# A change to a kernel

A Trainium2 kernel in Tile. Each change is traced through the code before it is run; then its result is given, and at the end why.

## The inputs

From the reference program:

~~~python
D_MODEL = 1024
BATCH = 1
SEQ = 256
DEPTH = 2
MEM_LEN = 256
HEAD_DIM = 64
LRU_WIDTH = 256
LRU_BLOCKS = 4
LRU_BLOCK = LRU_WIDTH // LRU_BLOCKS
CONV_WIDTH = 4
LRU_C = 8.0
FOX_HEADS = 8
FOX_WIDTH = FOX_HEADS * HEAD_DIM
RET_HEADS = 4
RET_WIDTH = RET_HEADS * HEAD_DIM
MIX_WIDTH = LRU_WIDTH + FOX_WIDTH + RET_WIDTH
SPLIT_SIZES = (LRU_WIDTH, LRU_WIDTH, FOX_WIDTH, FOX_WIDTH, FOX_WIDTH, FOX_HEADS, RET_WIDTH, RET_WIDTH, RET_WIDTH, RET_WIDTH)
IN_WIDTH = sum(SPLIT_SIZES)
CROSS_HEADS = 4
CROSS_HEAD_DIM = D_MODEL // CROSS_HEADS
D_FF = ((8 * D_MODEL + 3 * 256 - 1) // (3 * 256)) * 256
Q_BLOCK = 128
RET_CHUNK = 128
ROPE_THETA = 10000.0
EPS = 1e-6
NSA_HEADS = 8
NSA_KV_HEADS = 2
CMP_LEN = 32
CMP_STRIDE = 16
CMP_HIDDEN = 256
SLC_LEN = 64
SLC_TOPN = 16
NSA_WINDOW = 512
FORCE_SCORE = 1e4
SB_HEADS = 4
SWA_HEADS = 4
SWA_KV_HEADS = 2
SWA_WINDOW = 128
NUM_BUCKETS = 32
MAX_DISTANCE = 128
N_BIAS_HEADS = NSA_HEADS + SWA_HEADS
D_FF_2 = 2816
NORM_EPS = 1e-6
def setup_inputs(seed=0):
    out = dict(first_inputs(seed))
    for name, value in second_inputs(seed + 1).items():
        if name != "x":
            out[name + "_2"] = value
    return out
def setup_inputs(seed=0):
    import zlib
    import numpy as np
    out = dict(_drawn_inputs(seed))
    spreads = {}
    factors = {'post_mix_g': 2.709,
     'b_rg': 8.0,
     'b_ig': 8.0,
     'pre_cross_g': 3.152,
     'post_cross_g': 2.76,
     'pre_ffn_g': 2.673,
     'post_ffn_g': 3.909,
     'ffn1_norm_2': 8.0,
     'mix_norm_2': 8.0,
     'nsa_q_norm_2': 8.0,
     'nsa_k_norm_2': 8.0,
     'nsa_cmp_k_w1_2': 2.901,
     'nsa_cmp_k_w2_2': 2.865,
     'swa_q_norm_2': 8.0,
     'swa_k_norm_2': 8.0,
     'swa_sinks_2': 42.338,
     'ffn2_norm_2': 8.0}
    for name, (base, spread) in spreads.items():
        noise = np.random.default_rng([zlib.crc32(name.encode()), seed]).standard_normal(out[name].shape)
        drawn = base * np.exp(spread * noise) if base else spread * noise
        out[name] = __import__('jax').numpy.asarray(drawn.astype(out[name].dtype))
    for name, factor in factors.items():
        out[name] = (out[name] * factor).astype(out[name].dtype)
    return out
~~~

## The kernel

This version passes the check below. Parts that the changes do not touch are left out, as marked.

~~~python
import math
from contextlib import ExitStack
import concourse.bass as bass
import concourse.tile as tile
from concourse import mybir
from concourse._compat import with_exitstack
F32 = mybir.dt.float32
F32R = mybir.dt.float32r
BF16 = mybir.dt.bfloat16
I32 = mybir.dt.int32
AF = mybir.ActivationFunctionType
ALU = mybir.AluOpType
# ... lines 13 to 34 left out
GAIN = {"cross": 36, "ffn": 44, "ffn1": 52, "ffn2": 60}
# ... lines 36 to 41 stand in the diff
        self.raw_pool = ctx.enter_context(tc.tile_pool(name="w_raw", bufs=NRAW))
        self.pool = ctx.enter_context(tc.tile_pool(name="w_split", bufs=NPIECE))
# ... lines 44 to 49 stand in the diff
            a = min(a_chunk, k1 - k)
            ci = len(self.chunks)
            self.chunks.append((ap[k * P : (k + a) * P, c0:c1].rearrange("(a p) n -> p a n", p=P), a, b))
            for j in range(0, a, a_piece):
                n = min(a_piece, a - j)
                self.pieces.append([ci, j, n, b, split, j + n >= a, None, list(range(k + j, k + j + n)), gain])
    def start(self, n):
        self.raw = {}
        for _ in range(n):
# ... lines 59 to 63 left out
        t = self.raw_pool.tile([P, CHUNK], F32, tag="raw", name=f"raw{self.loaded}")
        v = t[:, : a * b].rearrange("p (a n) -> p a n", a=a)
        self.nc.sync.dma_start(v, ap)
        self.raw[self.loaded] = v
        self.loaded += 1
    def _make_upto(self, n):
        nc = self.nc
        n = min(n, len(self.pieces))
        while self.made < n:
            p = self.pieces[self.made]
            ci, j, a, b, split, last = p[:6]
            if ci >= self.loaded:
# ... lines 76 to 81 stand in the diff
                    flat = raw.rearrange("p a n -> p (a n)")
                    nc.scalar.copy(hi[:, : a * b], flat)
                    nc.vector.tensor_sub(lo[:, : a * b], flat, hi[:, : a * b].bitcast(F32))
                else:
                    for i, kt in enumerate(p[7]):
                        g, cs = p[8][:, kt : kt + 1], slice(i * b, (i + 1) * b)
# ... lines 88 to 93 stand in the diff
                    self._load()
# ... lines 95 to 97 left out
            self.made += 1
    def take(self):
        i = self.taken
# ... lines 101 to 106 stand in the diff
        self._make_upto(n if self.limit is None else min(n, self.limit))
    def ahead(self):
        self._make_upto(self.done_n + NPIECE)
    def allow(self, n, full=False):
        self.limit = None if n is None else self.made + n
# ... lines 112 to 115 left out
    def done(self, i):
# ... lines 117 to 122 left out
        p[6] = None
# ... lines 124 to 130 stand in the diff
    ctx.enter_context(tc.manual_schedule())
    count = [0]
    def nm(s):
        count[0] += 1
        return f"{s}_{count[0]}"
# ... lines 136 to 142 left out
    ps_aux = ctx.enter_context(tc.tile_pool(name="ps_aux", bufs=2, space=PSUM))
# ... lines 144 to 148 left out
        return ps_aux.tile([P, 512], F32, tag="aux", name=nm("aux"))
# ... lines 150 to 156 left out
        return Split(hi, lo)
# ... lines 158 to 191 stand in the diff
            pump(force=True)
    def need(T, kt, t):
        while (kt, t) not in T.ready:
            assert pump(force=True), f"nothing makes k tile {kt} of token tile {t}"
    def drain():
        while pump(force=True):
            pass
# ... lines 199 to 202 left out
    def mm_nat(dst, T, t, piece, first, last):
        hi, lo, kts, _ = piece
        b = hi.shape[2]
        for j, kt in enumerate(kts):
            need(T, kt, t)
            xs = slice(t * P, (t + 1) * P)
            for c in range(0, b, 512):
                e = min(c + 512, b)
                mm3(dst(t, c, e), T.hi[:, kt, xs], T.lo[:, kt, xs], hi[:, j, c:e], lo[:, j, c:e],
                    first and j == 0, last and j == len(kts) - 1)
    def nat_blocks(T, blocks, skew=0, after=None):
# ... lines 214 to 219 left out
        for i, n, mk, cb, st in seq:
# ... lines 221 to 223 left out
        def run(item, piece, t):
            i, n, cb, st = item
# ... lines 226 to 230 left out
        held = []
# ... lines 232 to 253 left out
    def stat_block(T, npieces, ncb, cb, dst=None):
        a = dst if dst is not None else acc()
        for i in range(npieces):
            piece = W.take()
            hi, lo, kts, idx = piece
            for j, kt in enumerate(kts):
                need(T, kt, 0)
                need(T, kt, 1)
                for c in range(ncb):
                    ps = a[:, c * S : (c + 1) * S]
                    cs = slice(c * P, (c + 1) * P)
                    first, last = i == 0 and j == 0, i == npieces - 1 and j == len(kts) - 1
# ... lines 266 to 274 left out
        for _ in gen:
            pass
    def out_rows(kt_of, npieces, tail, chain, n_fill=0, both=False, head=0, late=None):
        accs = (acc(), acc())
        dst = lambda t, c, e: accs[t][:, c:e]
        held = []
        def get(i):
            hi, lo, kts, idx = W.take()
            T, base = kt_of(kts[0])
            return T, (hi, lo, [k - base for k in kts], idx), i == 0, i == npieces - 1
# ... lines 285 to 362 left out
    def bcast_row(pool, row, n, tag, bufs=None):
# ... lines 364 to 385 left out
    def to_T(T, src, t, kt0, n, later=False):
# ... lines 387 to 400 left out
    class Norm:
        def __init__(self, g_row, T=None):
            self.g = None if g_row is None else gain(g_row)
            self.T = split_T() if T is None else T
            self.h, self.r = {}, {}
# ... lines 406 to 432 left out
    class Chain:
        def __init__(self, post_row, scale, make_next):
            self.post = None if post_row is None else gain(post_row)
            self.scale = scale
            self.next = make_next()
# ... lines 438 to 461 left out
    def ffn(norm, chain_maker, n_fill):
        T = norm.T
        with tc.tile_pool(name=nm("ffn"), bufs=2) as fp:
# ... lines 465 to 468 left out
            def gate_done(a):
                hold["g"] = []
                for t in (0, 1):
# ... lines 472 to 474 left out
                    hold["g"].append(s)
            def up_done(c0, n):
                def f(a):
                    g = hold["g"]
                    ns = []
                    for t in (0, 1):
                        y = g[t]
# ... lines 482 to 491 stand in the diff
# ... lines 492 to 502 left out
            out_rows(lambda k: (A, 0), FF // P, 4 if n_fill or chain.post is None else 5, chain, n_fill)
        return chain.next
# ... lines 505 to 552 left out
    def mixer1(l, T, cos, sin, next_maker):
        with tc.tile_pool(name=nm("mix1"), bufs=2) as mp:
# ... lines 555 to 598 left out
            def fox():
                st, nbs = {}, {}
# ... lines 601 to 605 left out
                def scores(h):
                    b, r = h // 2, (h % 2) * 64
                    nb = nbs.pop(h)
# ... lines 609 to 612 left out
                    softmax_rows(st, h, ps, nb, sums[:, :, h])
                def softmax_rows(st, h, ps, nb, sum_):
                    sc = mp.tile([P, 384], F32, tag="sc", name=nm("sc"))
                    pr = sc
                    for t, (c0, c1) in enumerate(((0, P), (P, 384))):
                        ngm = sm(1, "ngm")
                        nc.vector.tensor_tensor_reduce(sc[:, c0:c1], ps[:, c0:c1], nb[:, c0:c1], -1.0, 1e38, ALU.add, ALU.min, ngm)
                        nc.scalar.activation(pr[:, c0:c1], sc[:, c0:c1], AF.Exp, bias=ngm, scale=-1.0, accum_out=sum_[:, t : t + 1])
                    st[h] = pr
                load_nb(0)
                yield
# ... lines 624 to 629 stand in the diff
                           fv[:, :, h * 64 : h * 64 + 64])
                        if h % 4 == 3:
# ... lines 632 to 634 left out
# ... lines 635 to 651 stand in the diff
            lys = one([P, 2, S], "lys")
            def lxly_done(a):
# ... lines 654 to 656 left out
                side(lru())
            def lru():
                big = lambda tag: mp.tile([P, 2, S], F32, tag=tag, name=nm(tag), bufs=1)
# ... lines 660 to 672 stand in the diff
# ... lines 673 to 676 left out
                for b in (0, 1):
                    nc.scalar.activation(av[:, b, :], thr[:, b, :], AF.Exp, scale=sp4n[:, b : b + 1], bias=sp4n[:, b : b + 1])
# ... lines 679 to 693 stand in the diff
# ... lines 694 to 699 left out
                for kt in (0, 1):
                    for t in (0, 1):
                        M.ready.add((kt, t))
# ... lines 703 to 705 left out
            def rqk_done(a):
# ... lines 707 to 717 left out
                side(ret())
            def load_decay(h):
                t = mp.tile([P, S], F32, tag="dec", name=nm("dec"))
                o = C128["decay"][0] + h * S
# ... lines 722 to 728 stand in the diff
# ... lines 729 to 733 left out
                st = {}
                for i in range(4 + 2):
                    if i < 3:
                        decays.append(load_decay(i + 1))
                    if i >= 2:
# ... lines 739 to 746 stand in the diff
# ... lines 747 to 752 left out
                        decay = decays.pop(0)
                        nc.vector.tensor_tensor(w[:, 0:2, :], ps[:, : 2 * P].rearrange("p (a q) -> p a q", a=2),
# ... lines 755 to 761 stand in the diff
# ... lines 762 to 764 left out
# ... lines 765 to 779 stand in the diff
# ... lines 780 to 786 left out
            side(forget(fps))
            stat_block(T, 4, 4, lambda a: nc.vector.tensor_copy(fkT.rearrange("p c q -> p (c q)"), a))
            stat_block(T, 4, 4, lambda a: nc.scalar.activation(fqT.rearrange("p c q -> p (c q)"), a, AF.Copy, scale=0.125))
            side(fox())
# ... lines 791 to 820 left out
    def fill_steps(n):
# ... lines 822 to 824 left out
        for l, kind, c in todo:
            a = acc()
            for i in (0, 1):
                hi, lo, kts, idx = W.take()
                for j, kt in enumerate(kts):
# ... lines 830 to 833 left out
                    first, last = i == 0 and j == 0, i == 1 and j == len(kts) - 1
                    for b in (0, 1):
                        bs = slice(b * P, (b + 1) * P)
                        if kind == "k":
# ... lines 838 to 840 left out
                            mm(ps, lo[:, j, bs], MT.hi[:, kt, :], start=False, stop=last and b == 1)
                        else:
                            mm3(a[:, b * 512 : b * 512 + S], MT.hi[:, kt, bs], MT.lo[:, kt, bs], hi[:, j, :], lo[:, j, :], first, last)
# ... lines 844 to 853 left out
    kvd = {(l, kind): dpool.tile([4, P, 512], F32, tag=f"kv{l}{kind}", name=nm("kvd")) for l in range(DEPTH) for kind in ("k", "v")}
    def memory_norm():
        n = Norm(I["mem_norm_g"], mem["T"])
        for t in (0, 1):
            src = gpool.tile([P, D], F32, tag="h", name=nm("mem"))
            nc.sync.dma_start(src, I["mem"][0, t * P : (t + 1) * P, :])
            for _ in range(3):
# ... lines 861 to 867 stand in the diff
    def cross(l, norm, next_maker):
        T = norm.T
        with tc.tile_pool(name=nm("cross"), bufs=2) as mp:
            def load_kv(h):
                out_ = []
                for kind in ("k", "v"):
                    t = mp.tile([P, 2, S], F32, tag=f"m{kind}", name=nm(f"m{kind}"))
                    nc.scalar.dma_start(t.rearrange("p b n -> p (b n)"), kvd[l, kind][h])
                    out_.append(t)
                return out_
            kv = {0: load_kv(0)}
            bias = (bias_rows, bias_squares)[l](mp)
# ... lines 880 to 886 stand in the diff
                ps = aux()
                for t in (0, 1):
                    for c in (0, 1):
                        mm(ps[:, t * S : (t + 1) * S], qT[:, c, t * P : (t + 1) * P], kT[:, c, :], start=c == 0, stop=c == 1)
                ngm, sums = sm(2, "ngm"), sm(2, "csum")
                nc.vector.tensor_reduce(ngm, ps.rearrange("p (t k) -> p t k", t=2), axis=AX.X, op=ALU.max, negate=True)
                for t in (0, 1):
                    nc.vector.tensor_scalar(ngm[:, t : t + 1], ngm[:, t : t + 1], norm.r[t], None, op0=ALU.mult)
                pr = mp.tile([P, 2, S], F32, tag="cpr", name=nm("cpr"))
                for t in (0, 1):
                    nc.scalar.activation(pr[:, t, :], ps[:, t * S : (t + 1) * S], AF.Exp, bias=ngm[:, t : t + 1], scale=norm.r[t], accum_out=sums[:, t : t + 1])
                ri = sm(2, "cri")
# ... lines 899 to 912 stand in the diff
                        mm(ob[:, d * S : (d + 1) * S], v[:, c, d * P : (d + 1) * P], pt[:, c, :], start=c == 0, stop=c == 1)
                ov = ob.rearrange("p (d q) -> p d q", d=2)
                put(O.hi[:, 2 * h : 2 * h + 2, :], O.lo[:, 2 * h : 2 * h + 2, :], ov)
                for kt in (2 * h, 2 * h + 1):
                    O.ready.add((kt, 0))
                    O.ready.add((kt, 1))
            def q_done(h):
                def f(a):
                    qT = mp.tile([P, 2, S], F32, tag="cqT", name=nm("cqT"))
                    nc.scalar.activation(qT.rearrange("p c q -> p (c q)"), a[:, :512], AF.Copy, scale=1.0 / 16)
                    side(head(h, qT))
                return f
            for h in range(4):
                stat_block(T, 2, 2, q_done(h))
            chain = next_maker()
            finish(bias)
            out_rows(lambda k: (O, 0), 8, 4 if units["ffn", l] else 5, chain, units["ffn", l])
        return chain.next
# ... lines 931 to 958 left out
    def bias_rows(bp):
        one = lambda shape, tag: bp.tile(shape, F32, tag=tag, name=nm(tag), bufs=1)
        c32, rb, um, u = one([32, 863], "c32"), one([32, 12], "rb"), one([12, 383], "um"), one([12, 384], "u")
        for t, s_ in ((c32, c32d), (rb, I["rel_bias_2"]), (um, I["umask"])):
# ... lines 963 to 969 stand in the diff
# ... lines 970 to 982 left out
    def bias_squares(bp):
        anti = const(bp, "anti")
        hks = []
        def load(h):
            hk = bp.tile([P, 2, S], F32, tag="hk", name=nm("hk"))
            nc.sync.dma_start(hk, bass.AP(tensor=ud.tensor, offset=ud.offset + h * 384, ap=[[1, P], [384, 2], [1, S]]))
            hks.append(hk)
        load(0)
# ... lines 991 to 997 stand in the diff
            nc.scalar.copy(bt.rearrange("p h k -> p (h k)"), ps)
            nc.sync.dma_start(btiles[h : h + 2].rearrange("h p k -> p h k"), bt)
    def plan_mixer2(l):
# ... lines 1001 to 1010 left out
        for c, kv in ((0, "k"), (512, "v")):
            for k in (0, 1):
                W.plan(w, 2584 + D + c, 2584 + D + c + 512, 4 * k, 4 * k + 4, 4, 2)
                W.plan(I[f"nsa_cmp_{kv}_w1_2"][l], 0, 256, 8 * k, 8 * k + 8, 8, 4)
# ... lines 1015 to 1020 left out
    def mixer2(l, T, next_maker):
        with tc.tile_pool(name=nm("mix2"), bufs=2) as mp:
# ... lines 1023 to 1041 left out
            qT = one([P, 4, S], "qT")
# ... lines 1043 to 1083 left out
            def wkv_done(a):
# ... lines 1085 to 1087 left out
                nc.vector.tensor_copy(wv, v[:, :, P:S])
# ... lines 1089 to 1106 stand in the diff
                    for c in range(3):
# ... lines 1108 to 1114 stand in the diff
                for i in range(4 + 3):
                    if i >= 3:
# ... lines 1117 to 1128 stand in the diff
                            bias.append(load_bias(10 + i))
# ... lines 1130 to 1137 stand in the diff
                nc.scalar.activation(e8, e8, AF.Exp)
                nc.vector.tensor_add(e8, e8, sums)
                nc.vector.reciprocal(e8, e8)
# ... lines 1141 to 1147 stand in the diff
            def sqk_done(a):
# ... lines 1149 to 1151 left out
                side(both())
            def both():
                yield from sb()
                hold["sb"] = True
# ... lines 1156 to 1174 stand in the diff
                        mm(ps[:, P:S], nones, s[:, S:], start=False, stop=True)
                        mm(ps[:, S:384], lneg, s[:, S:], start=True, stop=True)
# ... lines 1177 to 1182 stand in the diff
                        ps = aux()
# ... lines 1184 to 1192 left out
# ... lines 1193 to 1202 stand in the diff
            def nq_done(a):
                n = ta()
                nc.scalar.activation(n, a, AF.Square)
                def later():
# ... lines 1207 to 1217 stand in the diff
                            turn(ps[:, r * P : (r + 1) * P], n[:, t * 512 + r * P : t * 512 + (r + 1) * P], ident)
                        nc.vector.tensor_scalar(qT[:, :, t * P : (t + 1) * P], ps.rearrange("p (r q) -> p r q", r=4), qn, 0.125, op0=ALU.mult, op1=ALU.mult)
                        yield
                hold["nq"] = later()
                side(hold["nq"])
            def nkv_done(a):
                v = halves(a)
                hold["kk"] = kk = one([P, 2, 2, P], "kk")
                finish(hold["nq"])
# ... lines 1227 to 1232 left out
                side(compress_blocks())
            def nwin_done(a):
# ... lines 1235 to 1239 left out
                side(nsa())
# ... lines 1241 to 1247 stand in the diff
# ... lines 1248 to 1250 left out
                    for g in (0, 1):
                        for u in (0, 1):
                            rs = slice(u * 64, u * 64 + 64)
# ... lines 1254 to 1260 stand in the diff
                hold["blocks_ready"] = True
            def compress_mm():
                while "blocks_ready" not in hold or "sb" not in hold:
                    pump(force=True)
# ... lines 1265 to 1267 left out
                for k in (0, 1):
                    for i in range(4):
# ... lines 1270 to 1273 left out
                        if i == 3 and k == 1:
                            side(compress_attention(a))
                        pump()
                        yield True
            def nsa():
                kk = hold["kk"]
                kv = kk.rearrange("p t b n -> p (t b n)")
# ... lines 1281 to 1299 stand in the diff
                bias = [load_bias(0), load_bias(1)]
                st = {}
                for i in range(n + 3):
                    if i >= 3:
# ... lines 1304 to 1314 stand in the diff
                        if i + 2 < n:
# ... lines 1316 to 1325 stand in the diff
# ... lines 1326 to 1333 left out
            def group_out(g):
# ... lines 1335 to 1337 left out
# ... lines 1338 to 1344 stand in the diff
            def compress_attention(a):
# ... lines 1346 to 1352 stand in the diff
# ... lines 1353 to 1355 left out
# ... lines 1356 to 1362 stand in the diff
# ... lines 1363 to 1383 left out
                nc.scalar.activation(kc[:30, 0, :], ps[:30, :64], AF.Square, scale=0.125, accum_out=ss[:30])
# ... lines 1385 to 1512 left out
    for _ in range(NRAW - 1):
# ... lines 1514 to 1527 left out
        mem["T"] = Split(mem["pool"].tile([P, 8, S], F32R, tag="mhi", name="mhi"), mem["pool"].tile([P, 8, S], F32R, tag="mlo", name="mlo"))
# ... lines 1529 to 1591 left out
def _params(inputs):
    import numpy as np
    cols = []
    for l in range(DEPTH):
# ... lines 1596 to 1600 left out
        for name in ("nsa_q_norm_2", "nsa_k_norm_2", "swa_q_norm_2", "swa_k_norm_2"):
            cols.append(np.tile(np.asarray(inputs[name][l]), 2))
# ... lines 1603 to 1613 left out
    arrays, args = {}, {}
# ... lines 1615 to 1619 left out
        args[name] = nc.dram_tensor(f"in_{name}_dram", a.shape, _mybir.dt.from_np(a.dtype), kind="ExternalInput").ap()
# ... lines 1621 to 1625 left out
~~~

## The check

Each version is built for the chip and then run in the instruction-level simulator with its race detector on. The run must end, and the outputs must be finite and agree with the reference within bounds. A version can fail by a data race, a semaphore race, a deadlock, NaN or inf, wrong values, a read of memory that it has not written, or a refusal by the build. The simulator fills memory that was never written with NaN and refuses most reads of bytes that still belong to an earlier tile. Tile gives a tile its slot at its first write; tiles of one tag take their slots in the order in which the code first writes them, while other ready work may be reordered; a deadlock over slots is found when the kernel is built. The race detector takes semaphore waits and drains, with what follows from them, as order. Queue order serves between TensorE's matmuls and transposes, except in the row-tile case below; on another engine it does not order a compute instruction's write after an earlier compute instruction's read, whatever the distance. It also counts as data races, when nothing orders them, two engines on one PSUM bank and 32-partition quadrant, reads included; two matmuls from different row tiles of one tiling mode into one bank and quadrant; and two Pool instructions in which different Q7 cores both read or both write the same 16 partitions, the cores being counted from each operand's start partition. A wait on an engine's compute instruction covers its earlier compute instructions. Most reads of SBUF or PSUM bytes last written under another tensor's name are refused, padding included.

## Change 1, to the kernel above

~~~diff
--- before.py
+++ after.py
@@ -36,6 +36,54 @@
 class Split:
     def __init__(self, hi, lo):
         self.hi, self.lo, self.ready, self.late = hi, lo, set(), {}
+class Pace:
+    FIXED = {"vector": (0.065, 1.045e-3), "scalar": (0.075, 0.86e-3), "gpsimd": (0.13, 2.15e-3)}
+    def __init__(self, nc):
+        self.nc, self.tensor, self.sync = nc, nc.tensor, nc.sync
+        self.products = 0.0
+        self.at = {}
+        self.begin()
+        for name in self.FIXED:
+            self.at[name] = 0.0
+            setattr(self, name, Paced(self, name, getattr(nc, name)))
+    def begin(self):
+        self.ready = self.end = self.products
+        self.last = "tensor"
+    def product(self, us):
+        self.products += us
+        self.ready = self.products + 0.25
+        self.end = max(self.end, self.ready)
+        self.last = "tensor"
+    def op(self, name, f, args, kwargs):
+        n = 1
+        for a in list(args[:3]) + [kwargs.get("accum_out")]:
+            shape = getattr(a, "shape", None)
+            if shape is not None:
+                k = 1
+                for s in shape[1:]:
+                    k *= s
+                n = max(n, k)
+        fixed, each = self.FIXED[name]
+        if kwargs.get("op") == ALU.pow:
+            fixed, each = 0.3, 0.165
+        start = max(self.at[name], self.products)
+        if self.last != name:
+            start = max(start, self.ready)
+        self.at[name] = start + fixed + each * n + (0.09 if kwargs.get("accum_out") is not None else 0.0)
+        self.ready = self.at[name] + 0.1
+        self.end = max(self.end, self.ready)
+        self.last = name
+class Paced:
+    def __init__(self, pace, name, engine):
+        self.pace, self.name, self.engine = pace, name, engine
+    def __getattr__(self, op):
+        f = getattr(self.engine, op)
+        if "dma" in op:
+            return f
+        def call(*args, **kwargs):
+            self.pace.op(self.name, f, args, kwargs)
+            return f(*args, **kwargs)
+        return call
 class Weights:
     def __init__(self, nc, ctx, tc):
         self.nc = nc
@@ -44,6 +92,7 @@
         self.chunks, self.pieces = [], []
         self.loaded = self.made = self.taken = self.done_n = 0
         self.limit = None
+        self.when = {}
     def plan(self, ap, c0, c1, k0, k1, a_chunk, a_piece, split=True, gain=None):
         b = c1 - c0
         for k in range(k0, k1, a_chunk):
@@ -76,6 +125,8 @@
                 return
             raw = self.raw[ci][:, j : j + a, :]
             if split:
+                before = nc.ready, nc.end, nc.last
+                nc.begin()
                 hi = self.pool.tile([P, PIECE], F32R, tag="hi", name=f"whi{self.made}")
                 lo = self.pool.tile([P, PIECE], F32R, tag="lo", name=f"wlo{self.made}")
                 if p[8] is None:
@@ -88,6 +139,8 @@
                         nc.scalar.activation(hi[:, cs], raw[:, i, :], AF.Copy, scale=g)
                         nc.vector.scalar_tensor_tensor(lo[:, cs], raw[:, i, :], g, hi[:, cs].bitcast(F32), op0=ALU.mult, op1=ALU.subtract)
                 p[6] = (hi[:, : a * b].rearrange("p (a n) -> p a n", a=a), lo[:, : a * b].rearrange("p (a n) -> p a n", a=a))
+                self.when[self.made] = nc.end
+                nc.ready, nc.end, nc.last = before
                 if last:
                     self.made += 1
                     del self.raw[ci]
@@ -101,6 +154,7 @@
         self.taken += 1
         self._make_upto(i + 1)
         assert self.made > i, "a piece is asked for before its buffers are free"
+        self.nc.products = max(self.nc.products, self.when.pop(i, 0.0))
         return self.pieces[i][6] + (self.pieces[i][7], i)
     def refill(self):
         n = self.done_n + NPIECE - 1
@@ -124,7 +178,7 @@
         self.refill()
 @with_exitstack
 def tile_two_blocks(ctx, tc, I, out, upto=None, dbg=None, start=0):
-    nc = tc.nc
+    nc = Pace(tc.nc)
     def dump(name, ap):
         if dbg and name in dbg:
             nc.sync.dma_start(dbg[name], ap)
@@ -158,34 +212,47 @@
     def put(dst_hi, dst_lo, src, engine=None):
         nc.scalar.copy(dst_hi, src)
         nc.vector.tensor_sub(dst_lo, src, dst_hi.bitcast(F32))
-    clock = [0.0]
     sides = []
     def mm(ps, a, b, start, stop):
         n = 1
         for k in b.shape[1:]:
             n *= k
-        clock[0] += n / 2400.0 * (1 if b.dtype == F32R else 4)
+        nc.product(n / 2400.0 * (1 if b.dtype == F32R else 4))
         nc.tensor.matmul(ps, a, b, start=start, stop=stop)
     def turn(ps, src, by):
-        clock[0] += 0.107
+        nc.product(0.107)
         nc.tensor.transpose(ps, src, by)
     def side(gen):
-        sides.append([gen, 0.0])
+        sides.append([gen, nc.end, False])
+    def until(t):
+        if t > nc.products:
+            yield t
     def pump(n=1, force=False):
-        moved = False
-        n = max(n, len(sides) - 1)
-        for _ in range(n):
-            ready = [i for i in sides if force or i[1] <= clock[0]]
-            if not ready:
+        def step(item):
+            sides.remove(item)
+            nc.begin()
+            try:
+                r = next(item[0])
+            except StopIteration:
+                return True
+            item[1] = nc.end if r is True else r or 0.0
+            item[2] = r is False
+            sides.append(item)
+            return r is not False
+        moved = any([step(i) for i in list(sides) if i[2]])
+        for _ in range(max(n, len(sides) - 1)):
+            ready = [i for i in sides if not i[2]]
+            due = [i for i in ready if i[1] <= nc.products]
+            if due:
+                step(due[0])
+            elif force and ready and not moved:
+                i = min(ready, key=lambda i: i[1])
+                nc.products = max(nc.products, i[1])
+                step(i)
+            else:
                 break
             moved = True
-            item = ready[0]
-            sides.remove(item)
-            try:
-                item[1] = clock[0] + (next(item[0]) or 0.0)
-                sides.append(item)
-            except StopIteration:
-                pass
+        nc.begin()
         return moved
     def finish(gen):
         while any(i[0] is gen for i in sides):
@@ -482,10 +549,10 @@
                         nc.vector.scalar_tensor_tensor(y[:, :n], a[:, t * 512 : t * 512 + n], norm.r[t], g[t][:, :n], op0=ALU.mult, op1=ALU.mult)
                         ns.append(y)
                     def later():
-                        yield 2.5
+                        yield True
                         for t in (0, 1):
                             to_T(A, ns[t], t, c0 // P, n // P)
-                            yield 1.0
+                            yield True
                     side(later())
                 return f
             def set_n(n):
@@ -624,6 +691,7 @@
                 for i in range(8 + 3):
                     if 0 <= i - 3 < 8:
                         h = i - 3
+                        yield from until(st.pop(("T at", h)))
                         if h % 4 == 0:
                             ob = obank()
                         pv(ob[:, : 2 * S].rearrange("p (t n) -> p t n", t=2)[:, :, (h % 4) * 64 : (h % 4) * 64 + 64], st.pop(("T", h)),
@@ -635,17 +703,20 @@
                             nc.vector.reciprocal(ri, sums[:, :, 4 * g_ : 4 * g_ + 4])
                             nc.vector.tensor_tensor(fo.rearrange("p t (h d) -> p (t h) d", h=4), ob.rearrange("p (a d) -> p a d", d=64),
                                                     ri.rearrange("p t h -> p (t h)").unsqueeze(2).to_broadcast([P, 8, 64]), op=ALU.mult)
-                            yield 4.0
+                            yield True
                             for t in (0, 1):
                                 to_T(M, fo[:, t, :], t, 2 + 2 * g_, 2)
                                 yield
                     if 0 <= i - 2 < 8:
+                        yield from until(st.pop(("at", i - 2)))
                         st[("T", i - 2)] = transpose_probs(mp, st.pop(i - 2))
+                        st["T at", i - 2] = nc.end
                         yield
                     if i < 8:
                         if i < 7:
                             load_nb(i + 1)
                         scores(i)
+                        st["at", i] = nc.end
                         yield
             lxf = one([P, 2 * (3 + S)], "lxp")
             lxp = lxf.rearrange("p (b q) -> p b q", b=2)
@@ -660,13 +731,13 @@
                 cv, thr, thi_, av = big("cv"), big("thr"), big("thi_"), big("av")
                 th = lxf[:, : 2 * S].rearrange("p (b q) -> p b q", b=2)
                 while not lru_consts:
-                    yield
+                    yield False
                 sp4, sp4n, hb = (lru_consts[0][:, l, c : c + n] for c, n in ((0, 2), (2, 2), (4, 4)))
                 for b in (0, 1):
                     nc.vector.tensor_scalar(cv[:, b, :], lxp[:, b, 0:S], pcol(l, 4 * b), pcol(l, 8 + b), op0=ALU.mult, op1=ALU.add)
                     for j in (1, 2, 3):
                         nc.vector.scalar_tensor_tensor(cv[:, b, :], lxp[:, b, j : j + S], pcol(l, 4 * b + j), cv[:, b, :], op0=ALU.mult, op1=ALU.add)
-                    yield 2.0 + 3.0 * b
+                    yield True
                 for g_, dst in ((0, thr), (1, thi_)):
                     ps = aux()
                     for b in (0, 1):
@@ -679,15 +750,15 @@
                     nc.scalar.activation(th[:, b, :], thr[:, b, :], AF.Tanh, scale=sp4[:, b : b + 1], bias=sp4[:, b : b + 1])
                 fl = lambda t_: t_.rearrange("p b q -> p (b q)")
                 nc.gpsimd.tensor_tensor(fl(thr), fl(lys), fl(lys), op=ALU.mult)
-                yield 2.5
+                yield True
                 nc.vector.tensor_scalar(fl(thr), fl(thr), 0.044715, 1.0, op0=ALU.mult, op1=ALU.add)
                 nc.gpsimd.tensor_tensor(fl(thr), fl(thr), fl(lys), op=ALU.mult)
                 nc.vector.scalar_tensor_tensor(fl(thi_), fl(thi_), 1.0, fl(cv), op0=ALU.add, op1=ALU.mult)
                 nc.gpsimd.tensor_tensor(fl(cv), fl(av), fl(av), op=ALU.mult)
-                yield 4.0
+                yield True
                 nc.scalar.activation(fl(thr), fl(thr), AF.Tanh, scale=math.sqrt(2.0 / math.pi))
                 nc.vector.scalar_tensor_tensor(fl(th), fl(cv), 1.0, fl(th), op0=ALU.add, op1=ALU.mult)
-                yield 1.5
+                yield True
                 nc.scalar.activation(fl(th), fl(th), AF.Sqrt)
                 nc.vector.scalar_tensor_tensor(fl(lys), fl(thr), 1.0, fl(lys), op0=ALU.add, op1=ALU.mult)
                 yield
@@ -722,7 +793,7 @@
                 nc.scalar.dma_start(t, cst[:, o : o + S])
                 return t
             def ret():
-                yield 4.0
+                yield True
                 ry, sg = (rot[:, t, :].rearrange("p (t n) -> p t n", t=2) for t in (0, 1))
                 for t in (0, 1):
                     ps = aux()
@@ -739,8 +810,9 @@
                         h = i - 2
                         if h == 0:
                             while "rvg" not in flags:
-                                yield
+                                yield False
                             ob = obank("o1")
+                        yield from until(st.pop(("at", h)))
                         pv(ob.rearrange("p (t n) -> p t n", t=2)[:, :, h * 64 : h * 64 + 64], st.pop(h), rvg[:, :, h * 64 : h * 64 + 64])
                     if i < 4:
                         b, r = i // 2, (i % 2) * 64
@@ -755,7 +827,8 @@
                                                 decay[:, :P].unsqueeze(1).to_broadcast([P, 2, P]), op=ALU.mult)
                         nc.vector.tensor_tensor(w[:, 2, :], ps[:, 2 * P : 3 * P], decay[:, P:], op=ALU.mult)
                         st[i] = (w[:, 0, :], w[:, 2, :], w[:, 1, :])
-                    yield 1.2
+                        st["at", i] = nc.end
+                    yield
                 g8 = lambda t_: t_.rearrange("p t (h d) -> p (t h) d", h=4)
                 yv = g8(ry)
                 ov = ob.rearrange("p (a d) -> p a d", d=64)
@@ -765,15 +838,15 @@
                 nc.vector.tensor_tensor(yv, ov, s8.unsqueeze(2).to_broadcast([P, 8, 64]), op=ALU.subtract)
                 nc.scalar.activation(sq, yv, AF.Square)
                 nc.scalar.activation(sg, rvg[:, :, S:], AF.Tanh, scale=0.5)
-                yield 3.5
+                yield True
                 nc.vector.tensor_reduce(v8, sq, axis=AX.X, op=ALU.add)
                 r8 = sm(8, "r8")
                 rsqrt_eps(r8, v8, 1.0 / 64)
                 nc.vector.scalar_tensor_tensor(sg, sg, 1.0, rvg[:, :, S:], op0=ALU.add, op1=ALU.mult)
-                yield 3.0
+                yield True
                 nc.vector.tensor_tensor(yv, yv, r8.unsqueeze(2).to_broadcast([P, 8, 64]), op=ALU.mult)
                 nc.vector.scalar_tensor_tensor(ry, sg, 0.5, ry, op0=ALU.mult, op1=ALU.mult)
-                yield 2.0
+                yield True
                 for t in (0, 1):
                     to_T(M, ry[:, t, :], t, 6, 2)
             nat_blocks(T, [(4, dst_tiles, fv_done)], skew=4)
@@ -861,7 +934,7 @@
                 yield
             for _ in n.steps(t, src):
                 yield
-            yield 5.0
+            yield True
             for c in (0, 1):
                 to_T(n.T, n.h[t][:, c * 512 :], t, 4 * c, 4)
                 yield
@@ -880,7 +953,7 @@
             side(bias)
             O = split_T()
             def head(h, qT):
-                yield 2.0
+                yield True
                 kT, v = kv.pop(h)
                 if h < 3:
                     kv[h + 1] = load_kv(h + 1)
@@ -899,14 +972,14 @@
                 nc.vector.reciprocal(ri, sums)
                 for t in (0, 1):
                     nc.vector.tensor_scalar(pr[:, t, :], pr[:, t, :], ri[:, t : t + 1], None, op0=ALU.mult)
-                yield 4.5
+                yield True
                 ps = aux()
                 for t in (0, 1):
                     for c in (0, 1):
                         turn(ps[:, c * S + t * P : c * S + (t + 1) * P], pr[:, t, c * P : (c + 1) * P], ident)
                 pt = mp.tile([P, 2, S], F32, tag="cpt", name=nm("cpt"))
                 nc.scalar.copy(pt.rearrange("p c q -> p (c q)"), ps)
-                yield 2.0
+                yield True
                 ob = obank(f"o{h % 2}")
                 for d in (0, 1):
                     for c in (0, 1):
@@ -963,7 +1036,7 @@
             nc.sync.dma_start(t, s_)
         cmask = const(bp, "cmask")
         nc.gpsimd.memset(u[:, 383:], 0.0)
-        yield 12.0
+        yield nc.products + 12.0
         ps = aux()
         mm(ps[:12, :383], rb, c32[:, :383], start=True, stop=True)
         nc.vector.tensor_tensor(u[:, :383], ps[:12, :383], um, op=ALU.add)
@@ -991,7 +1064,7 @@
         for h in range(0, 12, 2):
             if h + 2 < 12:
                 load(h + 2)
-            yield 12.0 if h == 0 else 2.5
+            yield nc.products + (12.0 if h == 0 else 2.5)
             ps = aux()
             mm(ps, anti, hks.pop(0).rearrange("p h k -> p (h k)"), start=True, stop=True)
             bt = bp.tile([P, 2, S], F32, tag="bts", name=nm("bts"))
@@ -1089,18 +1162,18 @@
                 hold["wqk_ready"] = True
             def swa():
                 while "wqk_ready" not in hold or "blocks_ready" not in hold:
-                    yield
+                    yield False
                 w = hold["wqk"]
                 nc.vector.tensor_scalar(nsnk, snk, -1.0, None, op0=ALU.mult)
                 sq = ta()[:, :768]
                 nc.scalar.activation(sq, w, AF.Square)
                 s12, r12 = sm(12, "s12"), sm(12, "r12")
-                yield 2.0
+                yield True
                 nc.vector.tensor_reduce(s12, gd(sq), axis=AX.X, op=ALU.add)
                 rsqrt_eps(r12, s12, 1.0 / 64)
-                yield 3.0
+                yield True
                 nc.vector.tensor_tensor(gd(sq), gd(w), r12.unsqueeze(2).to_broadcast([P, 12, 64]), op=ALU.mult)
-                yield 2.5
+                yield True
                 for t in (0, 1):
                     ps = aux()
                     ts_ = slice(t * P, (t + 1) * P)
@@ -1108,7 +1181,7 @@
                         turn(ps[:, c * P : (c + 1) * P], sq[:, t * 384 + c * P : t * 384 + (c + 1) * P], ident)
                     nc.vector.tensor_scalar(wqT[:, :, ts_], ps[:, : 2 * P].rearrange("p (r q) -> p r q", r=2), swq, 0.125, op0=ALU.mult, op1=ALU.mult)
                     nc.vector.tensor_scalar(wkT[:, ts_], ps[:, 2 * P : 384], swk, None, op0=ALU.mult)
-                    yield 1.0
+                    yield True
                 ngm, sums = mp.tile([P, 8], F32, tag="wng", name=nm("wng")), mp.tile([P, 8], F32, tag="wsm", name=nm("wsm"))
                 bias = [load_bias(8), load_bias(9)]
                 st = {}
@@ -1117,12 +1190,15 @@
                         h = i - 3
                         if h == 0:
                             while "cmp" not in hold:
-                                yield
+                                yield False
                             ob = obank("o1")
                         g = h // 2
+                        yield from until(st.pop(("T at", h)))
                         pv(halves(ob)[:, :, h * 64 : (h + 1) * 64], st.pop(("T", h)), wv[:, :, g * 64 : (g + 1) * 64])
                     if 0 <= i - 2 < 4:
+                        yield from until(st.pop(("at", i - 2)))
                         st["T", i - 2] = turned("s", st.pop(i - 2))
+                        st["T at", i - 2] = nc.end
                         yield
                     if i < 4:
                         if i < 2:
@@ -1130,8 +1206,8 @@
                         g, r = i // 2, i % 2
                         ps = scores(wqT[:, r, :], wkT, slice(g * 64, g * 64 + 64))
                         st[i] = probs("s", ps, bias.pop(0), sums[:, 2 * i : 2 * i + 2], ngm[:, 2 * i : 2 * i + 2], nsnk[:, i : i + 1])
+                        st["at", i] = nc.end
                         yield
-                yield
                 e8 = sm(8, "e8")
                 nc.vector.tensor_tensor(e8.rearrange("p (h t) -> p h t", t=2), ngm.rearrange("p (h t) -> p h t", t=2),
                                         snk.unsqueeze(2).to_broadcast([P, 4, 2]), op=ALU.add)
@@ -1141,7 +1217,7 @@
                 y = one([P, 512], "ys")
                 for t in (0, 1):
                     nc.vector.tensor_tensor(gd(halves(y)[:, t]), gd(halves(ob)[:, t]), e8.rearrange("p (h t) -> p h t", t=2)[:, :, t : t + 1].to_broadcast([P, 4, 64]), op=ALU.mult)
-                yield 2.5
+                yield True
                 for t in (0, 1):
                     to_T(Y, halves(y)[:, t, :], t, 6, 2)
                     yield
@@ -1156,19 +1232,20 @@
                 yield from swa()
             def sb():
                 w = hold["sqk"].rearrange("p (c q) -> p c q", c=4)
-                yield 2.0
+                yield True
                 st = {}
                 for i in range(4 + 3):
                     if i >= 3:
                         h = i - 3
                         if h == 0:
                             while "wqk" not in hold:
-                                yield
-                            yield 4.0
+                                yield False
                             ob = obank("o1")
+                        yield from until(st.pop(("w at", h)))
                         wt = st.pop(("w", h))
                         pv(halves(ob)[:, :, h * 64 : (h + 1) * 64], (wt[:, :P], wt[:, P : 2 * P], wt[:, 2 * P :]), sv[:, :, h * 64 : (h + 1) * 64])
                     if 0 <= i - 2 < 4:
+                        yield from until(st.pop(("at", i - 2)))
                         z, s = st.pop(i - 2)
                         ps = aux()
                         mm(ps[:, :S], lneg, s[:, :S], start=True, stop=False)
@@ -1177,6 +1254,7 @@
                         nc.vector.tensor_tensor(z, ps[:, :384], z, op=ALU.add)
                         nc.scalar.activation(z, z, AF.Exp)
                         st["w", i - 2] = z
+                        st["w at", i - 2] = nc.end
                         yield
                     if i < 4:
                         b, rs = i // 2, slice((i % 2) * 64, (i % 2) * 64 + 64)
@@ -1193,10 +1271,11 @@
                         nc.scalar.activation(s, s, AF.Ln, bias=1.0)
                         nc.vector.scalar_tensor_tensor(s, z, 0.0, s, op0=ALU.max, op1=ALU.add)
                         st[i] = (z, s)
-                        yield 2.0
+                        st["at", i] = nc.end
+                        yield
                 y = one([P, 512], "ys")
                 nc.scalar.copy(y, ob)
-                yield 2.5
+                yield True
                 for t in (0, 1):
                     to_T(Y, halves(y)[:, t, :], t, 4, 2)
                     yield
@@ -1207,11 +1286,11 @@
                     s16, r16 = sm(16, "s16"), sm(16, "r16")
                     nc.vector.tensor_reduce(s16, gd(n), axis=AX.X, op=ALU.add)
                     rsqrt_eps(r16, s16, 1.0 / 64)
-                    yield 4.5
+                    yield True
                     for t in (0, 1):
                         nc.vector.tensor_tensor(halves(n)[:, t].rearrange("p (r g d) -> p g r d", r=4, g=2), halves(a)[:, t].rearrange("p (g r d) -> p g r d", g=2, r=4),
                                                 r16[:, t * 8 : t * 8 + 8].rearrange("p (g r) -> p g r", g=2).unsqueeze(3).to_broadcast([P, 2, 4, 64]), op=ALU.mult)
-                    yield 2.5
+                    yield True
                     for t in (0, 1):
                         ps = aux()
                         for r in range(4):
@@ -1241,7 +1320,7 @@
             def compress_blocks():
                 d = hold["dup"]
                 blocks = hold["blocks"] = t4()[:, :960].rearrange("p (k j m) -> p k j m", k=2, j=16)
-                yield 1.0
+                yield True
                 pos = pcol(l, 20, 16)
                 for k in (0, 1):
                     ps = aux()
@@ -1254,7 +1333,7 @@
                             base = ps[rs, g * S + u : g * S + S]
                             win = bass.AP(tensor=base.tensor, offset=base.offset, ap=[list(base.ap[0]), [2, 16], [16, 15]])
                             nc.vector.tensor_tensor(blocks[rs, k, :, g * 15 : g * 15 + 15], win, pos[rs].unsqueeze(2).to_broadcast([64, 16, 15]), op=ALU.add)
-                        yield 1.0
+                        yield True
                 hi, lo = (t4().bitcast(F32R)[:, :960].rearrange("p (k j m) -> p k j m", k=2, j=16) for _ in (0, 1))
                 hold["blocks_hi"], hold["blocks_lo"] = hi, lo
                 put(hi, lo, blocks)
@@ -1281,19 +1360,19 @@
                 sq = t2()
                 nc.scalar.activation(sq, kv, AF.Square)
                 nc.vector.tensor_scalar(gate, gate, 0.5, 0.5, op0=ALU.mult, op1=ALU.add)
-                yield 1.0
+                yield True
                 s8, r8 = sm(8, "s8"), sm(8, "r8")
                 nc.vector.tensor_reduce(s8, gd(sq), axis=AX.X, op=ALU.add)
                 rsqrt_eps(r8, s8, 1.0 / 64)
-                yield 3.0
+                yield True
                 nc.vector.tensor_tensor(gd(kv), gd(kv), r8.unsqueeze(2).to_broadcast([P, 8, 64]), op=ALU.mult)
-                yield 2.0
+                yield True
                 ps = aux()
                 for b in (0, 1):
                     for t in (0, 1):
                         turn(ps[:, b * S + t * P : b * S + (t + 1) * P], kk[:, t, b, :], ident)
                 nc.vector.tensor_scalar(kT, halves(ps), kn, None, op0=ALU.mult)
-                yield 2.0
+                yield True
                 sums = mp.tile([P, 2, 2, 8], F32, tag="nsm", name=nm("nsm"), bufs=1)
                 units = [(g, b, r) for g in (0, 1) for b in (0, 1) for r in range(4)]
                 n = len(units)
@@ -1304,11 +1383,14 @@
                         g, b, r = units[i - 3]
                         if r == 0:
                             ob = obank("o0")
+                        yield from until(st.pop(("T at", i - 3)))
                         pv(halves(ob)[:, :, r * 64 : (r + 1) * 64], st.pop(("T", i - 3)), vsw[:, b, :, g * 64 : (g + 1) * 64])
                         if r == 3:
                             branch_out(g, b, ob, sums)
                     if 0 <= i - 2 < n:
+                        yield from until(st.pop(("at", i - 2)))
                         st["T", i - 2] = turned("n", st.pop(i - 2))
+                        st["T at", i - 2] = nc.end
                         yield
                     if i < n:
                         g, b, r = units[i]
@@ -1316,10 +1398,11 @@
                             bias.append(load_bias(units[i + 2][0] * 4 + units[i + 2][2]))
                         ps = scores(qT[:, r, :], kT[:, b, :], slice(g * 64, g * 64 + 64))
                         st[i] = probs("n", ps, bias.pop(0), sums[:, b, :, g * 4 + r], sm(2, "ngm"))
+                        st["at", i] = nc.end
                         yield
                     if i >= 3 and units[i - 3][1:] == (1, 3):
                         while "pcT" not in hold:
-                            yield
+                            yield False
                         yield from group_out(units[i - 3][0])
             def branch_out(g, b, ob, sums):
                 c = mp.tile([P, 2, 4], F32, tag="co", name=nm("co"))
@@ -1338,7 +1421,7 @@
                 for t in (0, 1):
                     mm(ps[:, t * S : (t + 1) * S], pcT[:, t * P : (t + 1) * P], vbd[:, g * S : (g + 1) * S], start=True, stop=True)
                 nc.vector.tensor_tensor(y, ps, y, op=ALU.add)
-                yield 2.0
+                yield True
                 for t in (0, 1):
                     to_T(Y, halves(y)[:, t, :], t, 2 * g, 2)
                     yield
@@ -1346,7 +1429,7 @@
                 raw = t2()[:30]
                 nc.scalar.copy(raw, a[:30])
                 hold["cmp"] = True
-                yield 4.0
+                yield True
                 ps = aux()
                 for k in (0, 1):
                     for b in (0, 1):
@@ -1356,7 +1439,7 @@
                 fl = lambda t_: t_.rearrange("p k b m -> p (k b m)")
                 nc.scalar.activation(fl(hid), ps[:, :120], AF.Copy, scale=0.5)
                 tanh(fl(th_), ps[:, :120])
-                yield 1.0
+                yield True
                 w2 = [one([P, 2, 64], f"w2{k}") for k in (0, 1)]
                 for k, n in ((0, "k"), (1, "v")):
                     nc.sync.dma_start(w2[k], I[f"nsa_cmp_{n}_w2_2"][l].rearrange("(b p) d -> p b d", p=P))
~~~

### Trace

1. Hunks in the diff's order.
   - `Pace`/`Paced` are new Python wrappers over the engines, with a modelled clock `products`, `at`, `ready`, `end`.
   - `Weights` gains `self.when`, saves and restores `nc.ready, nc.end, nc.last`, and raises `nc.products` in `take`.
   - `nc = Pace(tc.nc)`.
   - `mm`, `turn`, `side`, `until` and `pump` change the emission order of side generators.
   - `later` in `ffn`, and `fox`, `lru`, `ret`, `memory_norm`, `head`, the bias generators, `swa`, `sb`, `nq_done`, `compress_blocks`, `nsa`, `group_out` and `compress_attention` get other yields, plus `"at"`/`"T at"` entries in `st`.
   - No shape, slice, pool, tag, bank or semaphore line is altered. Tags whose use can interleave differently include `aux` (2 slots), `o0`/`o1`, `cpr`, `cqT`, `mk`/`mv`.

2. Does the wrapper alter an instruction? `call` runs `self.pace.op(...)` and then `return f(*args, **kwargs)`: same arguments, same engine. For `"dma" in op` the bound method itself comes back. `tensor` and `sync` are the raw engines. `op` reads `args[:3]` through `getattr(a, "shape", None)`, so floats and `None` are skipped. For `nc.scalar.activation(n, a, AF.Square)` with [P,1024], n = 1024 and 0.075 + 0.88 µs is booked. `__init__` calls `begin` before `at` is filled, and `begin` touches only `products`. `Paced` sets its three fields in `__init__`, so `__getattr__` does not recurse on them. Attributes of `nc` used in the printed body are only engines and the new methods and fields. Uses in omitted lines cannot be judged.

3. Does `_make_upto` have the new methods? `nc = self.nc` there; `nc.begin()` needs a `Pace`. The construction of `W` is among lines left out, so it rests on the `nc` that the function now defines. `self.when[self.made] = nc.end` comes before `self.made += 1`, so key 0 belongs to piece 0, as `take` pops `i`. An unsplit piece has no entry, and `pop(i, 0.0)` covers it. Pieces and their buffers are made under the same `limit` and `done_n` counts.

4. Does `pump` still progress? Take sides = [A due 0.0, B waiting]. The first line steps B; on `False` it returns False and keeps `item[2]`. Then `range(max(1, 1))`: A is due and stepped, so moved is True. Take sides = [A due at 9, products 5], forced: `due` is empty, `not moved` holds, products becomes 9 and A steps. Unforced, it breaks. Empty sides break and return False. If all wait without success, the result is False, where the old code returned True for a spin that did nothing; `need` would assert there and the old loop would never have ended. A waiter freed by a step is polled at the next call, because that step returned moved True, so `drain` does not quit early.

5. Are any numeric yields left relative? A number is now an absolute time. The bias generators were turned into `nc.products + 12.0`; `until` yields `t`. An omitted relative number would only be due sooner, and plain `yield` gives 0.0. The waits between conflicting accesses come from Tile's dependencies, not these times, so an early step costs stalls and no race.

6. Are the new `st` keys present when popped? In `fox`, i=0 stores `("at",0)`; i=2 pops it and stores `("T at",0)`; i=3 pops that for h=0. Middle i=7: pops `("T at",4)` (stored at i=6), pops `("at",5)` (stored at i=5), stores `("at",7)`. Last i=10: pops `("T at",7)`, stored at i=9. `ret`: i=2 pops `("at",0)`, i=5 pops `("at",3)`. `sb`: `("w at",0)` stored at i=2, popped at i=3; last i=6 pops `("w at",3)`, stored at i=5. `swa` follows the same pattern. `nsa` with n=16 ends at i=18 popping `("T at",15)`, stored at i=17. No tuple clashes with `("T", h)` or an integer.

7. Does an extra yield in a generator let a slot be requested too early? Within one generator program order is unchanged. Fox's `sc` has 2 slots: at i, `transpose_probs` of i-2 is emitted before `scores(i)`, so at most two are open. `ob` is assigned before `until` in `ret` and `nsa`, but its slot is taken at `pv`, the first write.

8. Can two generators interleave on `o1`? `both` runs `yield from sb()`, then sets `hold["sb"]`, then `swa`: sequential. Heads of `cross` take `o{h % 2}` and finish `put` with no yield in between. `swa` still waits for `"cmp"` before its `obank("o1")`, and `compress_attention` sets it after reading `a`. `nsa` asks for `o0`. No crossing is shown.

9. `cross`: could head 1 do `kv.pop(1)` before head 0 loads it? Head 0 is queued one stat block earlier, and each head's first step only yields. If both are due, list order steps head 0, head 1, then head 0 again, which loads 1 before head 1's second step. For `cpr` with 2 slots, head 2 would have to write before head 0's transposes; head 0 would need to lag two stat blocks of about 5 µs each. `take` raises `products` to the end of the weight work on Vector and Scalar, so engine backlog pulls the clock along and due heads are stepped. This closes as unlikely rather than impossible.

10. `aux` across yields: in `compress_blocks`, the `yield True` stands in the `g` loop, so `ps` is read for g=0, control leaves, and g=1 is read later. With 2 slots, a second further `aux()` tile from other generators inside that gap would have to wait if the first is still held, and the last read of `ps` stands later in the code. `sb` now emits scores 0 and 1 on consecutive plain yields where `yield 2.0` spaced them. Does that meet the gap? `sb` is queued by `sqk_done`, the blocks by `nkv_done`; the order of these projections is left out. The held read depends only on `ps`, `pos` and `blocks`, so no data cycle forms by itself; a cycle needs the order of the Vector stream to be fixed against it. The `yield 1.0` there exposed the same tile to other sides, so the span is not new, only its length. It stays a possible slot deadlock, not one derivable from printed lines.

11. Waits with `yield False`: `"rvg"`, `"wqk"`, `"wqk_ready"`, `"cmp"`, `"pcT"`, `lru_consts` and `blocks_ready` are set by the main path or by other sides, and none of the setters printed waits on its own waiter. `compress_mm` loops on `pump(force=True)` until `"sb"`; `sb` needs only `"wqk"` from the main path, as it did with the spin.

12. Weighing: no arithmetic, operand, address or first read is altered, so wrong values, NaN, stale reads and semaphore faults have no source here. The riskiest new interleaving is the `aux` tile of `compress_blocks`, held over a longer gap; the line nearest to closing it is the read `nc.vector.tensor_tensor(blocks[rs, k, :, ...], win, ...)`, which needs nothing from later tiles. The forecast is a pass, with a slot deadlock at build as the main alternative.

Verdict before the run: it passes the check (chance of passing: 66 in 100).

### Result

The version deadlocked.

~~~text
DeadlockException: Deadlock detected!
Tile mv_236_2382 (needed by I-2383, InstDMACopy from kernel.py::948) is waiting for a slot of tag 'mv' of pool 'cross_208' (bufs=2); all of that tag's slots are held by mv_210_2074, mv_229_2343.
Tile aux_249_2450 (needed by I-2451, InstMatmult from kernel.py::224) is waiting for a slot of tag 'aux' of pool 'ps_aux' (bufs=2); all of that tag's slots are held by aux_237_2384, aux_244_2417.
Tile raw35_2516 (needed by I-2517, InstDMACopy from kernel.py::115) is waiting for a slot of tag 'raw' of pool 'w_raw' (bufs=3); all of that tag's slots are held by raw32_2196, raw33_2296, raw34_2378.
If the tiles on a line above must be live at the same time, raise bufs= for their tag or give some of them another tag.
  line 1705, in kernel: with _tile.TileContext(nc) as tc:
~~~

## Trying a fix

The first line sets it off. In `cross`, `mv_210` is head 0's v and `mv_229` head 1's, loaded by head 0's second step. That step names 230 to 234 (`aux`, `ngm`, `csum`, `cpr`, `cri`); 235 and `mv_236` follow at once, so head 1 loads head 2's pair before head 0's third step. `mv_236` needs `mv_210` free, but head 0's later `nc.scalar.copy(pt...)` queues behind that Scalar DMA, and its PV reads need `pt`. `aux_237` is head 1's scores, held for its `Exp`; the other `aux` and the `raw` line are likely consequences. The `yield True` that replaced `yield 2.0` in `head` is due at once. Head h-1 must end before head h starts. Finishing it in `q_done`, before `cqT`, also guards that tag. `compress_blocks` likewise holds an `aux` tile across a yield.

~~~diff
--- before.py
+++ after.py
@@ -953,4 +953,5 @@
             side(bias)
             O = split_T()
+            heads = []
             def head(h, qT):
                 yield True
@@ -992,7 +993,10 @@
             def q_done(h):
                 def f(a):
+                    if heads:
+                        finish(heads[-1])
                     qT = mp.tile([P, 2, S], F32, tag="cqT", name=nm("cqT"))
                     nc.scalar.activation(qT.rearrange("p c q -> p (c q)"), a[:, :512], AF.Copy, scale=1.0 / 16)
-                    side(head(h, qT))
+                    heads.append(head(h, qT))
+                    side(heads[-1])
                 return f
             for h in range(4):
@@ -1334,5 +1338,5 @@
                             win = bass.AP(tensor=base.tensor, offset=base.offset, ap=[list(base.ap[0]), [2, 16], [16, 15]])
                             nc.vector.tensor_tensor(blocks[rs, k, :, g * 15 : g * 15 + 15], win, pos[rs].unsqueeze(2).to_broadcast([64, 16, 15]), op=ALU.add)
-                        yield True
+                    yield True
                 hi, lo = (t4().bitcast(F32R)[:, :960].rearrange("p (k j m) -> p k j m", k=2, j=16) for _ in (0, 1))
                 hold["blocks_hi"], hold["blocks_lo"] = hi, lo
~~~

At most one head is open, so the third `mk`/`mv` pair is requested only after the first pair's last reads are written; `cqT`, `cpr` and `cpt` keep within two slots. `head` waits on no flag, so `finish` ends. In `compress_blocks` the `aux` tile is fully read before control leaves. The forced pumps also move the bias generator, which can alter the interleaving. The main risk is a second slot deadlock in a mixer that this one hid, since all pacing changed. Chance of passing: 70 in 100.

The patched version passed the check.

The passing run bears out the slot cycle in `cross`; the patched version was not run on a chip. The patch cures the fault but adds more order than needed. "Head h-1 must end before head h starts" is false: it is enough that it ends before head h loads head h+1. Adjacent heads no longer overlap. The count of 230 to 234 rests on `sm` taking one number for each call, and its definition is among the lines left out; the printed lines and the names in the message fit that count. The `compress_blocks` hunk, untested alone, is unproven.

## Why change 1 failed

The rule comes from code and message: a load that finds all of its tag's slots taken, placed in an in-order stream ahead of the work that each of them needs to come free, never starts. The load in `head` also stands in the passing kernel; there the fixed delays `yield 2.0` and `yield 4.5` likely put head 0's copy first. With `yield True`, head 0's third step waits for its modelled end instead.

On a chip. The build stops while the instructions are being ordered, so no program exists and nothing reaches a chip.

The trace in hindsight. Step 9 failed. It wrote "head 0, head 1, then head 0 again, which loads 1 before head 1's second step" and checked only that `kv.pop(1)` finds its key. The next step in that order can be head 1's second, which loads head 2 while head 0 still needs `v`. It counted `cpr` only, whose third tile needs head 0 to lag two stat blocks; for `mv` one adjacent overlap suffices. The printed `bufs=2` of the pool, `nc.scalar.dma_start` in `load_kv` and the later `nc.scalar.copy(pt...)` showed the cycle. Its "due heads are stepped" does not help where head 0's third step is not yet due.

Step 7 looked inside one generator, which cannot show this. Step 5's "costs stalls and no race" passed over a slot wait that never ends.

Step 10's `aux` suspicion in `compress_blocks` is not settled: the patched version moves that yield together with the mend in `cross`, and the reported deadlock does not need it. Step 12 named that tile the riskiest new interleaving; the run pointed to the `mv` prefetch in `cross`.

To carry over. When a change moves the steps of interleaved generators, count for each tag the tiles open at every overlap that the new order allows. Where a tile must wait for a slot, check whether its first write sits in an engine's stream ahead of an instruction that the release of its slot needs.
